# A change to a kernel

A Trainium2 kernel in Tile. Each change is traced through the code before it is run; then its result is given, and at the end why.

## The inputs

From the reference program:

~~~python
D_MODEL = 1024
BATCH = 1
SEQ = 1024
DEPTH = 1
GRID_W = 64
CTX_LEN = 256
LRU_WIDTH = 1280
LRU_BLOCKS = 16
LRU_BLOCK = LRU_WIDTH // LRU_BLOCKS
LRU_CONV = 4
LRU_C = 8.0
RWKV_HEAD = 64
RWKV_WIDTH = 1024
RWKV_HEADS = RWKV_WIDTH // RWKV_HEAD
LORA_W = 64
LORA_A = 64
LORA_G = 160
RWKV_IN = 3 * RWKV_WIDTH + 2 * LORA_W + 2 * LORA_A + LORA_G
N_IN = 2 * LRU_WIDTH + RWKV_IN + 2 * D_MODEL
D_FF = ((8 * D_MODEL // 3 + 255) // 256) * 256
RMS_EPS = 1e-6
GN_EPS = 64e-5
L2_EPS = 1e-12
kernel_name = 'hybrid_rglru_rwkv7_prefix_block'
~~~

The reference program's inputs, by name, type and shape:

~~~text
x: float32 [1, 1024, 1024]
c: float32 [1, 1024]
ctx: float32 [1, 256, 1024]
c_ctx: float32 [1024]
norm_mix_g: float32 [1, 1024]
norm_ffn_g: float32 [1, 1024]
w_mod: float32 [1, 1024, 6144]
b_mod: float32 [1, 6144]
w_in: float32 [1, 1024, 8096]
lru_conv_w: float32 [1, 2, 4, 1280]
lru_conv_b: float32 [1, 2, 1280]
lru_wa: float32 [1, 2, 16, 80, 80]
lru_ba: float32 [1, 2, 1280]
lru_wx: float32 [1, 2, 16, 80, 80]
lru_bx: float32 [1, 2, 1280]
lru_lambda: float32 [1, 2, 1280]
w_o_lru: float32 [1, 1280, 1024]
rwkv_mu: float32 [1, 2, 3488]
rwkv_w0: float32 [1, 2, 1024]
rwkv_w2: float32 [1, 2, 64, 1024]
rwkv_a0: float32 [1, 2, 1024]
rwkv_a2: float32 [1, 2, 64, 1024]
rwkv_g2: float32 [1, 160, 1024]
rwkv_k_k: float32 [1, 1024]
rwkv_k_a: float32 [1, 1024]
rwkv_r_k: float32 [1, 16, 64]
rwkv_ln_g: float32 [1, 1024]
rwkv_ln_b: float32 [1, 1024]
w_o_rwkv: float32 [1, 1024, 1024]
w_out: float32 [1, 1024, 1024]
w_ffn_in: float32 [1, 1024, 5632]
w_ffn_out: float32 [1, 2816, 1024]
norm_final_g: float32 [1024]
~~~

## The kernel

This version passes the check below. Parts that the changes do not touch are left out, as marked.

~~~python
import math
from contextlib import ExitStack
import concourse.bass as bass
import concourse.tile as tile
from concourse import mybir
from concourse._compat import with_exitstack
F32 = mybir.dt.float32
F32R = mybir.dt.float32r
AF = mybir.ActivationFunctionType
ALU = mybir.AluOpType
AX = mybir.AxisListType
PSUM = bass.MemoryType.PSUM
DRAM = bass.MemoryType.DRAM
P = 128
D = 1024
KD = D // P
SEQ = 1024
CTX = 256
T = SEQ + CTX
# ... lines 20 to 24 left out
NH = 16
NU = 2 * NH
NSTEP = T // 32
# ... lines 28 to 31 left out
NEGC0 = -C0
RMS_EPS = 1e-6
GN_EPS = 64e-5
L2_EPS = 1e-12
# ... lines 36 to 41 stand in the diff
    act_last = None
    def act(self, *a, **b):
        ins = self.nc.scalar.activation(*a, **b).ins
        if self.act_last is not None:
            self.tc.add_manual_dep(ins, self.act_last, NOSYNC, reason="table order")
        self.act_last = ins.name
def bcast(ap, axis, n):
    a = ap.unsqueeze(axis)
    shape = list(a.shape)
    shape[axis] = n
    return a.to_broadcast(shape)
def split(nc, hi, lo, src, eng=None):
    nc.scalar.copy(hi, src)
    (eng or nc.vector).tensor_tensor(lo, src, hi.bitcast(F32), ALU.subtract)
def split2(nc, hi, lo, src, eng=None):
    nc.vector.tensor_copy(hi, src)
    (eng or nc.vector).tensor_tensor(lo, src, hi.bitcast(F32), ALU.subtract)
def load_split(k, src, n, tag, eng=None):
    nc = k.nc
    raw = k.wpool.tile([P, n], F32, name="wraw_" + tag, tag="wraw", bufs=k.wbufs[0])
    k.wlast = nc.sync.dma_start(raw, src).ins.name
# ... lines 63 to 70 left out
def rstd_all(k, pool, psum, src, n, tag, bufs=2):
    nc = k.nc
    sq = pool.tile([P, KD, n], F32, name="sq_" + tag, tag="sq", bufs=bufs)
    nc.scalar.activation(sq, src, AF.Square)
    for m in (4, 2, 1):
        nc.gpsimd.tensor_tensor(sq[:, 0:m], sq[:, 0:m], sq[:, m:2 * m], ALU.add)
    ss = psum.tile([P, 512], F32, name="ss_" + tag, tag="ss", bufs=k.ssbufs)
    nc.tensor.matmul(ss[:, 0:n], k.ones, sq[:, 0], start=True, stop=True)
    rt = pool.tile([P, n], F32, name="rt_" + tag, tag="rt", bufs=2)
    nc.scalar.activation(rt, ss[:, 0:n], AF.Sqrt, bias=k.eps_rms, scale=1.0 / D)
    rs = pool.tile([P, n], F32, name="rs_" + tag, tag="rstd", bufs=5)
    nc.vector.reciprocal(rs, rt)
    return rs
def modulated(k, pool, src, rs, n, gs, sh, hi, lo, tag, aside=()):
    nc = k.nc
    for kk in range(KD):
        t = pool(kk) if callable(pool) else pool.tile([P, n], F32, name=f"mt_{tag}_{kk}", tag="mt", bufs=4)
        if kk in aside:
            nc.scalar.activation(t, src[:, kk], AF.Identity, scale=gs[:, kk:kk + 1])
# ... lines 90 to 94 left out
def in_order(k, dma):
    if k.dma_last is not None:
        k.tc.add_manual_dep(dma.ins, k.dma_last, NOSYNC, reason="order")
# ... lines 98 to 102 left out
    ps = psum.tile([P, 2, 2], F32, name=f"psmod{t}", tag="psmod", bufs=2)
# ... lines 104 to 133 left out
    k.ident = small(k, "ident", [P, P])
# ... lines 135 to 147 left out
def phase0_h(k):
    nc, A = k.nc, k.A
    with k.tc.tile_pool(name="p0", bufs=1) as pool, k.tc.tile_pool(name="ps0", bufs=1, space=PSUM) as ps:
        csb = silu_rows(k, pool, 2)
        xs, rs = {}, {}
# ... lines 153 to 163 left out
        sh = k.cpool.tile([P, 2, KD], F32, name="sh_mix")
# ... lines 165 to 170 left out
def inproj(k, m, ps, segs, mt=P, src=None):
    nc = k.nc
    src = k.A["w_in"][m] if src is None else src
# ... lines 174 to 192 left out
def phase_ux(k):
    nc = k.nc
    k.inbufs = 3
    with k.tc.tile_pool(name="pux", bufs=1) as pool, k.tc.tile_pool(name="psux", bufs=2, space=PSUM) as ps, \
            k.tc.tile_pool(name="pl1", bufs=1) as k.lpool1, k.tc.tile_pool(name="plru", bufs=4) as lp:
# ... lines 198 to 201 left out
        done = 0
        for m in range(10):
            outs = inproj(k, UX0 + m, k.psin, SEGS)
            u = pool.tile([P, T], F32, name=f"ux{m}", tag="ux")
# ... lines 206 to 213 left out
        fill = plain(k)
# ... lines 215 to 223 left out
                    zv = pool.tile([P, T], F32, name=f"zv{j}", tag="ux")
                    shift(k, zv, outs, V0 + j - R0)
                v_rows(k, pool, ps, zv, j)
        for _ in bg:
# ... lines 228 to 230 left out
NFILL = 15
# ... lines 232 to 236 left out
    for m, dst, i in jobs[start:]:
# ... lines 238 to 242 left out
def prio_next(k, g, off):
    with k.tc.high_priority(offset=off):
        next(g, None)
# ... lines 246 to 257 left out
    nc.scalar.activation(e, ab, AF.Exp, scale=-1.0)
# ... lines 259 to 279 left out
UQ = CTX + 3 + SEQ + 1
LGB = (4, 4, 3, 4)
LHB = 3
LDUP = 32
def lru_blocks(k, pool, ps):
# ... lines 285 to 290 left out
    def load(n):
        up = ups[n % NUP]
        for dst, src in ((slice(0, LB), slice(n * LB, (n + 1) * LB)), (slice(LB, P), slice(n * LB + LDUP, (n + 1) * LB))):
            nc.sync.dma_start(up[dst, 3:3 + CTX], k.ux_d[src, SEQ:T])
            nc.sync.dma_start(up[dst, 6 + CTX:6 + CTX + SEQ], k.ux_d[src, 0:SEQ])
        gw = pool.tile([P, 2, 2, 2, LB], F32R, name=f"gw{n}", tag="gw", bufs=2)
        for i in range(2):
            raw = pool.tile([P, 4 * LB], F32, name=f"gwr{n}_{i}", tag="gwr", bufs=1)
            nc.sync.dma_start(raw, k.A["lru_w"][n][:, i * 4 * LB:(i + 1) * 4 * LB])
            gf = gw[:, i].rearrange("p g d c -> p (g d c)")
            nc.scalar.copy(gf, raw)
            nc.gpsimd.tensor_scalar(raw, raw, k.lsel[:, 1:2], None, ALU.mult)
            nc.vector.scalar_tensor_tensor(gf, gf.bitcast(F32), k.lsel[:, 0:1], raw, ALU.mult, ALU.add)
        return up, gw
    def conv(n):
        up, gw = load(n)
        out = []
        for d in range(2):
            xc = pool.tile([P, UQ], F32, name=f"lxc{n}_{d}", tag="lxc", bufs=LGB[3])
# ... lines 310 to 347 left out
    nxt = conv(0)
    yield
    for n in range(LBLK):
        cur_, nxt = nxt, None
        if CEARLY and n + 1 < LBLK:
            nxt = conv(n + 1)
# ... lines 354 to 357 left out
        cur = []
        for d in range(2):
            xc = cur_[d][0]
# ... lines 361 to 364 left out
            for o in (0, 512):
                hl = parts(n, d, xc, o, 512)
# ... lines 367 to 373 left out
            hl = parts(n, d, xc, 1024, w)
# ... lines 375 to 383 left out
        for d in range(2):
            xc, r, gi, a = cur[d]
# ... lines 386 to 393 left out
        prev = cur
        if not CEARLY and n + 1 < LBLK:
            nxt = conv(n + 1)
# ... lines 397 to 409 left out
def shift(k, z, outs, m, base=0):
# ... lines 411 to 426 left out
    for n, mu, sh in (("cmu", k.mu, [P, 27]), ("cmu2", k.mu2, [LORA_G2, 1])):
# ... lines 428 to 442 left out
def kk_norm(k, pool, ps, zk, u, parts):
# ... lines 444 to 456 left out
    for o, n, j in parts:
        rx = k.prep.tile([P, 4, 2, 64], F32, name=f"krx{u}_{o}", tag="ksq", bufs=2)
        nc.scalar.copy(rx[:, 0:n // P], bcast(rr[:, o // P:o // P + n // P], 3, 64))
        pb = ps.tile([P, 512], F32, name=f"kpb{u}_{o}", tag="aux")
# ... lines 461 to 464 left out
def v_rows(k, pool, ps, zv, j):
    nc = k.nc
    for o, n in SEGS:
        nt = n // P
        vt = pool.tile([P, 4, P], F32, name=f"vt{j}_{o}", tag="vt")
        pv = ps.tile([P, 4, P], F32, name=f"pv{j}_{o}", tag="aux", bufs=1)
        for t in range(nt):
            nc.tensor.transpose(pv[:, t], zv[:, o + t * P:o + (t + 1) * P], k.ident)
        nc.scalar.copy(vt[:, 0:nt], pv[:, 0:nt])
        nc.sync.dma_start(k.v_d.rearrange("(t p) c -> p t c", p=P)[:, o // P:o // P + nt, j * P:(j + 1) * P], vt[:, 0:nt])
def step_of(d, c):
    lat = SEQ // 32
    c = c + 8 if c < lat else c - lat
    return c if d == 0 else (7 - c if c < 8 else 47 - c)
def steps(ap, d, c, n, by=1, base=0):
    a = step_of(d, c) - base
    return ap[a::(by if d == 0 else -by)][0:n]
def wkv_operands(k, pool, ps, u, zr, zk, kk, ws, bc):
# ... lines 483 to 486 left out
    def gates(i):
        j, o = place(i)
        sl = slice(o, o + n)
        wh, wl = ws(j)
        Gs, as_ = [], []
        for d in range(2):
            G = k.gpad[d][k.gturn % 2]
            lo_, hi_ = (0, 64) if d == 0 else (1, 65)
            pz = ps.tile([P, 2, n], F32, name=f"pz{j}_{o}_{d}", tag="pz", bufs=1)
            for g in range(2):
                for w in (wh, wl):
                    nc.tensor.matmul(pz[:, g], w[:, g, d], k.lora[g][d][:, sl], start=(w is wh), stop=(w is wl))
            k.act(G[:, :, lo_:hi_], pz[:, 0].rearrange("p (a b) -> p a b", b=64), AF.Sigmoid, bias=k.w0[:, d, j:j + 1])
            a = pool.tile([P, n], F32, name=f"av{j}_{o}_{d}", tag="av", bufs=4)
            k.act(a, pz[:, 1], AF.Sigmoid, bias=k.a0[:, d, j:j + 1])
            f = G.rearrange("p a b -> p (a b)")
# ... lines 503 to 506 left out
            Gs.append(G)
            as_.append(a)
        k.gturn += 1
        return Gs, as_
    def operands(i, Gs, as_):
        j, o = place(i)
# ... lines 513 to 535 stand in the diff
            (nc.gpsimd if 2 in POOLOPS else nc.vector).tensor_tensor(o16(kb, 0), c16(kd), c16(ep), ALU.mult)
            nc.vector.scalar_tensor_tensor(a, kk[:, sl], -1.0, a, ALU.mult, ALU.mult)
            (nc.gpsimd if 1 in POOLOPS else nc.vector).tensor_tensor(o16(kb, 1), c16(a), c16(ep), ALU.mult)
            for h in range(2):
                r = slice(64 * h, 64 * h + 64)
                s3 = lambda t: t.rearrange("p (e c s) -> p e c s", c=2, s=32)[r]
                e3 = lambda w: em[:, :, w].rearrange("p e (c s) -> p e c s", s=32)[r]
                nc.gpsimd.tensor_tensor(kr[r, :, :, h, 1], s3(kk[:, sl]), e3(inc), ALU.mult)
                if lat:
# ... lines 545 to 551 stand in the diff
            pt = ps.tile([P, 4, P], F32, name=f"pkt{j}_{o}_{d}", tag="aux")
            for e in range(4):
# ... lines 554 to 571 stand in the diff
            nc.gpsimd.tensor_tensor(kds[0], kds[0], zr[:, sl], ALU.mult)
            pbn = ps.tile([P, 2, 2], F32, name=f"pbn{j}_{o}", tag="aux")
            for t in range(2):
                nc.tensor.matmul(pbn[:, t], kds[0][:, t * P:(t + 1) * P], k.rkblk[:, j], start=True, stop=True)
            nc.vector.tensor_copy(k.bonus[:, o // P:o // P + 2, j], pbn)
    for grp in ((0, 1), (2, 3)):
        ready = [(i,) + gates(i) for i in grp]
        for r in ready:
            operands(*r)
            yield
def wkv_inverse(k, pool, u, bc):
    nc = k.nc
    ctx = u < 2
    bpt = pool.tile([P, 32, 32], F32, name=f"bp{u}", tag="bp", bufs=1)
    nc.vector.transpose(bpt[0:64], bc[0:64])
    nc.vector.transpose(bpt[64:P, :, ::-1], bc[64:P, ::-1, :])
# ... lines 588 to 590 left out
    yield
    for t in range(31):
# ... lines 593 to 597 left out
        if t % 8 == 7:
            yield
    xo = pool.tile([P, 32, 32], F32, name=f"xo{u}", tag="bp", bufs=1)
# ... lines 601 to 603 left out
    for g in range(4):
        d, c = g // 2, g % 2
        src = xo[32 * g:32 * g + 32]
# ... lines 607 to 615 stand in the diff
    nc = k.nc
    sub = lambda out, a, b: nc.vector.tensor_tensor(out, a, b.bitcast(F32), ALU.subtract)
    z, z2 = [pool.tile([mt, SEQ], F32, name=f"gd{mt}", tag="zr", bufs=2) for mt in (P, LORA_G2)]
    shift(k, z, inproj(k, GD0, pin, LAT), GD0 - R0)
    k.act(z, z, AF.Sigmoid)
    zh, zl = [pool.tile([P, SEQ], F32R, name="gz" + n, tag="km", bufs=2) for n in "hl"]
# ... lines 622 to 624 left out
    zs = pool.tile([P, SEQ], F32R, name="gzs", tag="bc", bufs=1)
    q = [slice(32 * i, 32 * i + 32) for i in range(4)]
# ... lines 627 to 634 left out
    for i in range(2):
        c = slice(i * 512, i * 512 + 512)
        gh, gl, gx = pool.tile([P, 512], F32R, name=f"g2h{i}", tag="kb", bufs=KBB), gl2[:, i], gx2[:, i]
# ... lines 638 to 645 left out
    for t in range(8):
        s = slice(t * P, (t + 1) * P)
        for c, (gh, gl, gx) in enumerate(gs):
            pg = (ps.tile([P, 512], F32, name=f"pgate{t}_{c}", tag="aux") if GAUX else pin.tile([P, 512], F32, name=f"pgate{t}_{c}", tag="in", bufs=k.inbufs))
# ... lines 650 to 656 stand in the diff
    nc = k.nc
    k.lora = []
    for g, m in enumerate((WD0, AD0)):
        outs = inproj(k, m, pin, SEGS)
        x = [cp.tile([P, T], F32R, name=f"lora{g}_{d}") for d in range(2)]
        for o, n, t in ((0, SEQ, "zr"), (SEQ, CTX, "av")):
# ... lines 663 to 666 left out
            c = slice(o, o + n)
            for d in range(2):
                a, b = [slice(64 * i, 64 * i + 64) for i in (d, 1 - d)]
# ... lines 670 to 672 left out
def phase_a2(k, hc):
    nc, A, tc = k.nc, k.A, k.tc
    k.inbufs = 3
    NUNIT = 2 + KD
    with tc.tile_pool(name="pprep", bufs=1) as k.prep, tc.tile_pool(name="pa2c", bufs=1) as cp, \
            tc.tile_pool(name="pa2", bufs=2) as pool, tc.tile_pool(name="psa2", bufs=2, space=PSUM) as ps, \
            ExitStack() as right:
# ... lines 680 to 690 stand in the diff
        k.gpad, k.gturn = [], 0
        for d in range(2):
            g = [cp.tile([P, 4, 65], F32, name=f"gpad{d}_{i}") for i in range(2)]
            for t in g:
                nc.gpsimd.memset(t[:, :, (64 if d == 0 else 0):][:, :, 0:1], 0.0)
            k.gpad.append(g)
        k.msk = cp.tile([P, 2, 64], F32, name="msk")
        nc.sync.dma_start(k.msk, A["wkv_mask"])
# ... lines 699 to 704 stand in the diff
                    invs.pop(0)
        def weights(j):
# ... lines 707 to 713 stand in the diff
            return ws[j]
        def prepare(u):
            zk = pool.tile([P, SEQ], F32, name=f"zk{u}", tag="zk", bufs=2)
# ... lines 717 to 726 left out
        fill = plain(k, NFILL)
        nd = FILLA
        for _ in range(FILLA):
            next(fill)
# ... lines 731 to 733 left out
                    return (b + (d - b) * (x - a) / (c - a)) * (26 - NFILL)
            return 26 - NFILL
        nxt = prepare(0)
# ... lines 737 to 742 stand in the diff
                    if u == 0:
# ... lines 744 to 759 stand in the diff
NEND = 1
SETV = 0
SETDVE = 0
XDVE = 40
XACT = 0
PACE = 1
MORE = (1, 2, 3)
NRD = 3
XPACE = 1
GNI = 1
# ... lines 770 to 794 stand in the diff
    return ap[i0:i1 + 1:i1 - i0] if i1 > i0 else ap[i0::i1 - i0][0:2]
# ... lines 796 to 896 stand in the diff
    nc, A = k.nc, k.A
    for q in range(2):
        sl = slice(q * 512, q * 512 + 512)
        hs = []
        for i in range(10):
            r = slice(i * P, (i + 1) * P)
# ... lines 903 to 912 left out
        for o in range(KD):
# ... lines 914 to 917 left out
            for c in (slice(0, 5 * P), slice(5 * P, 10 * P)):
# ... lines 919 to 923 left out
            for i in range(10):
                c = slice(i * P, (i + 1) * P)
                hi, lo = hs[i]
                for x, (w, h) in enumerate(((whi, hi), (whi, lo), (wlo, hi))):
                    ins = nc.tensor.matmul(p, w[:, c], h, start=(i + x == 0), stop=(i == 9 and x == 2)).ins
                    if k.pe_after is not None:
                        k.tc.add_manual_dep(ins, k.pe_after, NOSYNC, reason="pace")
                        k.pe_after = None
                    yield 1
            nc.vector.tensor_tensor(g, p, g, ALU.mult)
            nc.sync.dma_start(k.t1_d[o * P:(o + 1) * P, sl], g)
FILL0 = 0
LASTN = 2
CTXP = 8
CTXO = 1500
SETO = 1000
TAIL = 45
FILLAT = (3, 7)
COPYD = (1, 3)
CTXW = 1
POOLOPS = (0,)
# ... lines 945 to 989 stand in the diff
            k.pe_after = k.pe_last
            if next(fill, 0) == 0:
                break
        k.pe_after = None
def adaln_rest(k):
    nc, A = k.nc, k.A
    csb = k.gnp.tile([P, D], F32, name="csb1", tag="rows", bufs=2)
    nc.sync.dma_start(csb, bcast(A["c_rows"][0], 0, P))
    nc.scalar.activation(csb, csb, AF.Silu)
    for t in range(16, 48):
        wm = k.gnp.tile([P, D], F32, name=f"wmr{t}", tag="big", bufs=GBUFS)
        ins = nc.sync.dma_start(wm, A["w_modT"][t - 8]).ins
        pace(k, ins)
        nc.vector.scalar_tensor_tensor(wm, wm, 1.0, csb, ALU.mult, ALU.mult, accum_out=k.modv[:, t, 0:1])
        nc.vector.tensor_tensor(k.modv[:, t, 0:1], k.modv[:, t, 0:1], k.bmod[:, t:t + 1], ALU.add)
        yield
HALVES = ((2, 3, 4, 5), (0, 1, 6, 7))
HSEGS = (((256, 0, 512),), ((0, 0, 256), (768, 256, 256)))
def half_load(k, half, dst, src, paced=False):
    for t, c, w in HSEGS[half]:
        ins = k.nc.sync.dma_start(dst[..., c:c + w], src[..., t:t + w]).ins
        if paced:
            pace(k, ins)
def pace(k, ins):
    k.tc.add_manual_dep(ins, k.wlast, NOSYNC, reason="pace")
def norms(k, pool, ps):
    k.lng, k.lnb = [pool.tile([P, D], F32, name="c_" + n, tag="rows", bufs=2) for n in ("lng", "lnb")]
    k.nc.sync.dma_start(k.lng, k.A["rwkv_ln_g"])
    k.nc.sync.dma_start(k.lnb, k.A["rwkv_ln_b"])
    for tb, last in ((3, 27), (4, 27), (2, 31), (5, 31), (1, 35), (6, 35)):
        while k.step < last:
            yield
        yield from group_norm(k, pool, ps, tb)
GBUFS = 7
def group_norm(k, pool, ps, tb, out=None):
    nc = k.nc
    tok = slice(tb * P, (tb + 1) * P)
    half = 0 if tb in HALVES[0] else 1
    col = HALVES[half].index(tb) * P
    big = lambda nm: pool.tile([P, NH, 64], F32, name=f"{nm}{tb}", tag="big", bufs=GBUFS)
    sm = lambda nm: pool.tile([P, NH], F32, name=f"{nm}{tb}", tag=nm, bufs=1)
    flat = lambda t: t.rearrange("p a i -> p (a i)")
    y, v, g = big("gy"), big("gv"), big("gg")
    y1 = k.c1p.tile([P, NH, 64], F32, name="gy1_7") if tb == 7 else big("gy1")
    for t, src in ((v, k.v_d), (g, k.gate_d), (y, k.y_d[0]), (y1, k.y_d[1])):
        nc.sync.dma_start(flat(t), src[tok])
    yield
    nc.gpsimd.tensor_tensor(v, v, bcast(k.bonus[:, tb].rearrange("p j h -> p (j h)"), 2, 64), ALU.mult)
# ... lines 1038 to 1043 left out
    s, s2, rt, rs = sm("gs"), sm("gs2"), sm("grt"), sm("grs")
# ... lines 1045 to 1077 left out
def proj(k, ps, name, w, nk, xs, n=512):
    nc = k.nc
    p = ps.tile([P, 512], F32, name=name, tag="mm", bufs=5)
# ... lines 1081 to 1089 left out
def rwkv_out(k, half, rhl, mhl, back, ready):
    nc, pool = k.nc, k.c1p
    for o in range(KD):
        w = ready.pop(0) if ready else rwkv_weight(k, half, o)
        rows = slice(o * P, (o + 1) * P)
# ... lines 1095 to 1111 left out
def phase_c1(k):
# ... lines 1113 to 1118 left out
        for _ in range(n):
            while gens and next(gens[0], 0) == 0:
                gens.pop(0)
    with tc.tile_pool(name="c1p", bufs=1) as k.c1p:
# ... lines 1123 to 1151 left out
    k.sh = nrm.tile([P, KD], F32, name="sh_ffn")
# ... lines 1153 to 1156 left out
def modt(k, box, kk, tag):
    if kk % 4 == 0:
        box[0] = k.gnp.tile([P, 4, 256], F32, name=f"mt_{tag}_{kk}", tag="big", bufs=GBUFS)
# ... lines 1160 to 1169 left out
def rstd(k, ss, tag):
    rt = k.gnp.tile([P, 256], F32, name="rt_" + tag, tag="rt", bufs=1)
    k.nc.scalar.activation(rt, ss, AF.Sqrt, bias=k.eps_rms, scale=1.0 / D)
    rs = k.gnp.tile([P, 256], F32, name="rs_" + tag, tag="rstd", bufs=2)
    k.nc.vector.reciprocal(rs, rt)
    return rs
def ffn_norm(k, half):
    h = pieces(k, f"h{half}", "hb", 4)
    for s in range(2):
        sl, ho = slice(half * 512 + s * 256, half * 512 + s * 256 + 256), slice(s * 256, s * 256 + 256)
        rs = rstd_x1(k, sl, f"f{half}_{s}")
# ... lines 1181 to 1189 left out
def phase_c2(k):
    nc, A, tc = k.nc, k.A, k.tc
    with tc.tile_pool(name="pc2f", bufs=2) as pool:
# ... lines 1193 to 1205 left out
        for f0, nf in FGROUPS:
            ah, al = pieces(k, f"a{f0}", "ha", 2)
            wout = lambda o, x="": load_split(k, A["w_ffn_out"][o][:, f0 * P:(f0 + nf) * P], nf * P, f"fo{f0}_{o}" + x)
            for i, q in [(i, q) for i in range(nf) for q in range(2)] if f0 else FIRST:
                if q == 0 or (f0 == 0 and i < NQ):
                    ws = win(f0 + i, f"_{q}")
                up(f0 + i, i, ws, q, ah, al)
                if q and (i or f0):
                    for _ in range(MORE[2]):
                        next(k.mod, None)
            if f0 + nf < KF:
                for o in range(KD):
                    w = wout(o)
                    for q in range(2):
                        down(o, q * 512, 512, w, nf, ah, al, f0)
            else:
                wh, wl = pieces(k, "fol", "hb", 4)
                for o in range(KD):
                    raw = k.wpool.tile([P, nf * P], F32, name=f"wraw_l{o}", tag="wraw", bufs=k.wbufs[0])
                    nc.sync.dma_start(raw, A["w_ffn_out"][o][:, f0 * P:])
                    split(nc, wh[:, o, 0:nf * P], wl[:, o, 0:nf * P], raw)
                for c, n in LASTC:
                    ss = k.ps2.tile([P, 512], F32, name=f"ss_o{c}", tag="ss", bufs=2)
                    for o in range(KD):
                        down(o, c, n, (wh[:, o], wl[:, o]), nf, ah, al, f0)
                        x = k.x1[:, o, c:c + n]
                        sq = k.gnp.tile([P, 512], F32, name=f"sq_o{c}_{o}", tag="big", bufs=GBUFS)
                        nc.scalar.activation(sq[:, 0:n], x, AF.Square)
                        nc.tensor.matmul(ss[:, 0:n], k.ones, sq[:, 0:n], start=(o == 0), stop=(o == KD - 1))
                        nc.scalar.activation(x, x, AF.Identity, scale=k.gfin[:, o:o + 1])
                    phase_out(k, c, n, ss)
def phase_out(k, c0, n, ss):
    nc = k.nc
    for c in range(c0, c0 + n, 256):
        rs = rstd(k, ss[:, c - c0:c - c0 + 256], f"o{c}")
        t0 = (256, 512, 0, 768)[c // 256]
        for q in range(OUTQ):
            m = KD // OUTQ
            xn = k.gnp.tile([P, 4, 256], F32, name=f"xo{c}_{q}", tag="big", bufs=GBUFS)[:, 0:m]
            (nc.gpsimd if q in OUTP else nc.vector).tensor_tensor(xn, k.x1[:, m * q:m * q + m, c:c + 256], bcast(rs, 1, m), ALU.mult)
            nc.sync.dma_start(k.out.rearrange("(k p) t -> p k t", p=P)[:, m * q:m * q + m, t0:t0 + 256], xn)
def scratch(k):
# ... lines 1248 to 1250 left out
    k.lru_d = t("lru_d", [LRU, SEQ])
    k.uy_d = t("uy_d", [LRU, SEQ])
    k.gl_d = t("gl_d", [D, SEQ])
    k.gr_d = t("gr_d", [D, SEQ])
# ... lines 1255 to 1265 stand in the diff
def tile_hybrid_block(ctx: ExitStack, tc: tile.TileContext, A, out, stop=None, dump=None):
    k = Ctx()
    k.tc, k.nc, k.A, k.out = tc, tc.nc, A, out
    pool = lambda *a, **b: ctx.enter_context(tc.tile_pool(*a, **b))
    k.cpool = pool(name="cpool", bufs=1)
    k.dpool = pool(name="dpool", bufs=1, space=DRAM)
    scratch(k)
    def end(name, **arrs):
        if dump is not None and stop == name:
# ... lines 1275 to 1279 left out
    with ExitStack() as ha, ExitStack() as hc:
        k.hpool = hp = ha.enter_context(tc.tile_pool(name="hpool", bufs=1))
        cp = hc.enter_context(tc.tile_pool(name="hcp", bufs=1, side="right"))
        k.h = [[p.tile([P, KD, n], F32R, name=f"h{n}{x}") for x in ("hi", "lo")] for p, n in ((hp, SEQ), (cp, CTX))]
        k.wpool = ha.enter_context(tc.tile_pool(name="wpool", bufs=2))
# ... lines 1285 to 1287 left out
        k.evp = ha.enter_context(tc.tile_pool(name="evp", bufs=1))
        k.psin = ha.enter_context(tc.tile_pool(name="psin", bufs=1, space=PSUM))
        phase_ux(k)
        if end("ux", ux=k.ux_d):
# ... lines 1292 to 1294 left out
        if end("a2", gate=k.gate_d, v=k.v_d, kr=k.kr_d, bonus=k.bonus, pd=k.pd_d):
            return
    k.root = ctx
    k.gnbufs = 1
    phase_b(k)
    if end("b", y=k.y_d, lruh=k.lru_d, uy=k.uy_d, gl=k.gl_d, gr=k.gr_d):
# ... lines 1301 to 1305 left out
    k.ps = pool(name="psc", bufs=1, space=PSUM)
    k.ps2 = pool(name="psd", bufs=1, space=PSUM)
    k.gnbufs = k.ssbufs = 1
    phase_c1(k)
    if end("c1", x1=k.x1):
# ... lines 1311 to 1413 left out
~~~

## The check

Each version is built for the chip and then run in the instruction-level simulator with its race detector on. The run must end, and the outputs must be finite and agree with the reference within bounds. A version can fail by a data race, a semaphore race, a deadlock, NaN or inf, wrong values, a read of memory that it has not written, or a refusal by the build. The simulator fills memory that was never written with NaN and refuses most reads of bytes that still belong to an earlier tile. Tile gives a tile its slot at its first write; tiles of one tag take their slots in the order in which the code first writes them, while other ready work may be reordered; a deadlock over slots is found when the kernel is built.

## Change 1, to the kernel above

~~~diff
--- before.py
+++ after.py
@@ -36,6 +36,8 @@
 LAT = ((0, 512), (512, 512))
 CTXS = ((SEQ, CTX),)
 SEGS = LAT + CTXS
+GROUPS = ((0, 1), (1, 1), (2, 2))
+GROUP_OF = [g for g, (_, nq) in enumerate(GROUPS) for _ in range(2 * nq)]
 UX0, UY0, R0, K0, V0, WD0, AD0, GD0, GL0, GR0 = 0, 10, 20, 28, 36, 44, 45, 46, 47, 55
 NOSYNC = mybir.DependencyInfo(mybir.DependencyClass.NoSync, mybir.DependencyReason.DATA)
 class Ctx:
@@ -513,23 +515,25 @@
         lat = o < SEQ
         base = 8 if lat else 0
         s0 = o // 64
+        gr = GROUP_OF[j]
+        jl = j - 2 * GROUPS[gr][0]
         sl = slice(i * n, i * n + n)
         tl = lambda nm, d, b=4: pool.tile([P, n], F32, name=f"{nm}{j}_{o}_{d}", tag=nm, bufs=b)
         kds, kms = [], []
         for d in range(2):
             G, a = Gs[d], as_[d]
             ex, inc = (slice(1, 65), slice(0, 64)) if d == 0 else (slice(0, 64), slice(1, 65))
-            ep = tl("ep", d)
+            ep = tl("ep", d, EPB)
             k.act(ep.rearrange("p (a b) -> p a b", b=64), G[:, :, ex], AF.Exp, scale=NEGC0)
-            em = pool.tile([P, 4, 65], F32, name=f"em{j}_{o}_{d}", tag="em", bufs=4)
+            em = pool.tile([P, 4, 65], F32, name=f"em{j}_{o}_{d}", tag="em", bufs=EPB)
             k.act(em, G, AF.Exp, scale=C0)
-            k.act(k.pdec[:, d, s0:s0 + 4, j], G[:, :, 0 if d == 0 else 64], AF.Exp, scale=NEGC0)
+            k.act(k.pdec[:, d, j, s0:s0 + 4], G[:, :, 0 if d == 0 else 64], AF.Exp, scale=NEGC0)
             kd = tl("kd%d" % d, d, 2)
             nc.scalar.activation(kd, a, AF.Identity, bias=k.ka1[:, j:j + 1], scale=k.ka[:, j:j + 1])
             (nc.gpsimd if 0 in POOLOPS else nc.vector).tensor_tensor(kd, kd, zk[:, sl], ALU.mult)
             kds.append(kd)
             kb = pool.tile([P, 4, 2, 2, 32], F32, name=f"kb{j}_{o}_{d}", tag="kb", bufs=KBB)
-            kr = k.krs[k.krn % 3]
+            kr = k.krs[k.krn % NKR]
             k.krn += 1
             c16 = lambda t: t.rearrange("p (a b) -> p a b", b=32)
             o16 = lambda t, x: t[:, :, :, x].rearrange("p e c s -> p (e c) s")
@@ -545,7 +549,7 @@
                     nc.gpsimd.tensor_tensor(kr[r, :, :, h, 0], s3(zr[:, sl]), e3(ex), ALU.mult)
                 else:
                     nc.gpsimd.memset(kr[r, :, :, h, 0].rearrange("p e c s -> p (e c) s"), 0.0)
-                nc.sync.dma_start(steps(k.kr_d[not lat], d, o // 32, 8, 1, base)[:, :, d * NH + 2 * j + h].rearrange("s p f -> p s f"),
+                nc.sync.dma_start(steps(k.kr_d[gr][not lat], d, o // 32, 8, 1, base)[:, :, d, 2 * jl + h].rearrange("s p f -> p s f"),
                                   kr[r, :, :, h].rearrange("p e c x s -> p (e c) (x s)"))
             km = pool.tile([P, 4, 2, P], F32, name=f"km{j}_{o}_{d}", tag="km", bufs=2)
             kmh = km.rearrange("p e x (h i) -> p e x h i", h=2)
@@ -554,18 +558,18 @@
                 nc.tensor.transpose(pt[:, e], kb[:, e].rearrange("p c x s -> p (c x s)"), k.ident)
             nc.scalar.copy(km[:, :, 0], pt)
             kms.append((km, kmh, kb, kr))
-        pm = ps.tile([P, 2, 4, 2, 64], F32, name=f"pm{j}_{o}", tag="pm", bufs=1)
         for d, (km, kmh, kb, kr) in enumerate(kms):
+            pm = ps.tile([P, 4, 2, 64], F32, name=f"pm{j}_{o}_{d}", tag="pm", bufs=1)
             for e in range(4):
                 for c in range(2):
-                    nc.tensor.matmul(pm[64 * c:64 * c + 64, d, e].rearrange("p h f -> p (h f)"), kb[:, e, c].rearrange("p x s -> p (x s)"),
+                    nc.tensor.matmul(pm[64 * c:64 * c + 64, e].rearrange("p h f -> p (h f)"), kb[:, e, c].rearrange("p x s -> p (x s)"),
                                      kr[:, e, c].rearrange("p h x s -> p (h x s)"), start=True, stop=True)
             for c in range(2):
                 g = slice(64 * d + 32 * c, 64 * d + 32 * c + 32)
-                nc.scalar.copy(bc[g, :, 4 * i:4 * i + 4].rearrange("s t e h -> s e h t"), pm[64 * c + 32:64 * c + 64, d, :, :, 32:64])
-            nc.vector.tensor_tensor(kmh[:, :, 1], pm[:, d], bcast(bcast(k.msk[:, d], 1, 2), 1, 4), ALU.mult)
+                nc.scalar.copy(bc[g, :, 4 * i:4 * i + 4].rearrange("s t e h -> s e h t"), pm[64 * c + 32:64 * c + 64, :, :, 32:64])
+            nc.vector.tensor_tensor(kmh[:, :, 1], pm, bcast(bcast(k.msk[:, d], 1, 2), 1, 4), ALU.mult)
             for c in range(2):
-                nc.sync.dma_start(steps(k.kbm_d[not lat], d, o // 32 + c, 4, 2, base)[:, :, d * KD + j].rearrange("e r x f -> r e (x f)"),
+                nc.sync.dma_start(steps(k.kbm_d[gr][not lat], d, o // 32 + c, 4, 2, base)[:, :, d, jl].rearrange("e r x f -> r e (x f)"),
                                   km[64 * c:64 * c + 64].rearrange("p e x f -> p e (x f)"))
         if lat:
             nc.gpsimd.tensor_tensor(kds[0], kds[0], kds[1], ALU.add)
@@ -607,9 +611,10 @@
         for i in range(4 if ctx else 1):
             jj = 4 * u + i if ctx else u - 2
             ne = 4 if ctx else 16
-            rows = (k.xc_d if ctx else k.x_d)[64 * d + 32 * ((jj % 4) // 2):][0:32].rearrange("p s f -> s p f")
-            f0 = (jj // 4) * 128 + (jj % 2) * 64
-            dst = steps(rows, d, (32 if ctx else 0) + c, ne, 2, 0 if ctx else 8)[:, :, f0:f0 + 64].rearrange("e p f -> p e f")
+            gr = GROUP_OF[jj]
+            jl = jj - 2 * GROUPS[gr][0]
+            rows = k.x_d[gr][ctx][64 * d + 32 * (jl % 2):][0:32, jl // 2].rearrange("p s f -> s p f")
+            dst = steps(rows, d, (32 if ctx else 0) + c, ne, 2, 0 if ctx else 8).rearrange("e p f -> p e f")
             nc.sync.dma_start(dst, src[:, 2 * ne * i:2 * ne * (i + 1)].rearrange("p (e h) t -> p e (h t)", h=2))
     yield
 def gate(k, pool, pin, ps):
@@ -650,7 +655,7 @@
             for i, (x, g) in enumerate(((zh, gh), (zh, gl), (zl, gh), (zs, gx))):
                 nc.tensor.matmul(pg, x[:, s], g, start=(i == 0), stop=(i == 3))
             for h, tag in enumerate(("ep", "em")):
-                e = pool.tile([P, 260], F32, name=f"gate{t}_{c}_{h}", tag=tag, bufs=4)[:, 0:256]
+                e = pool.tile([P, 260], F32, name=f"gate{t}_{c}_{h}", tag=tag, bufs=EPB)[:, 0:256]
                 nc.scalar.copy(e, pg[:, h * 256:h * 256 + 256])
                 nc.sync.dma_start(k.gate_d[s, c * 512 + h * 256:][:, 0:256], e)
 def lora_inputs(k, cp, pool, pin):
@@ -680,11 +685,11 @@
         pin = k.psin
         k.c2pool = cp
         a2_consts(k)
-        k.pdec = cp.tile([P, 2, 20, KD], F32, name="pdec")
+        k.pdec = cp.tile([P, 2, KD, 20], F32, name="pdec")
         k.reset = cp.tile([P, 261], F32, name="reset")
         nc.gpsimd.memset(k.reset, 1.0)
         nc.gpsimd.memset(k.reset[:, ::65], 0.0)
-        k.krs, k.krn = [cp.tile([P, 4, 2, 2, 2, 32], F32, name=f"krs{i}") for i in range(3)], 0
+        k.krs, k.krn = [cp.tile([P, 4, 2, 2, 2, 32], F32, name=f"krs{i}") for i in range(NKR)], 0
         for t in k.krs:
             for h in range(2):
                 nc.gpsimd.memset(t[64 * h:64 * h + 64, :, :, 1 - h], 0.0)
@@ -699,6 +704,8 @@
         lora_inputs(k, cp, pool, pin)
         gate(k, pool, pin, ps)
         invs, ws = [], {}
+        k.turn = 0
+        chains, cdue = [], 0
         def turn(n):
             for _ in range(n):
                 while invs and next(invs[0], 0) == 0:
@@ -707,7 +714,7 @@
             if j not in ws:
                 raw = k.wpool.tile([P, 512], F32, name=f"lwr{j}_{len(ws)}", tag="wraw", bufs=2)
                 nc.sync.dma_start(raw, A["lora_w"][j])
-                w = [pool.tile([P, 2, 2, P], F32R, name=f"lw{x}{j}", tag="lw" + x, bufs=2) for x in "hl"]
+                w = [pool.tile([P, 2, 2, P], F32R, name=f"lw{x}{j}", tag="lw" + x, bufs=1) for x in "hl"]
                 split2(nc, *[t.rearrange("p g d c -> p (g d c)") for t in w], raw)
                 ws.clear()
                 ws[j] = w
@@ -737,6 +744,23 @@
         for u in range(NUNIT):
             cur = nxt
             bc = pool.tile([P, 32, 16, 2], F32, name=f"bc{u}", tag="bc", bufs=1)
+            if u == QPOOL:
+                qp = right.enter_context(tc.tile_pool(name="qp", bufs=1, side="right"))
+                qt = None
+            if u in QSTART:
+                for x in chains:
+                    for _ in x:
+                        pass
+                u0, cn, cdue = u, 0, 0
+                g = QSTART[u][0]
+                def psum(nm, s):
+                    if s == 0 and nm == "u" and not hasattr(k, "qps"):
+                        k.qps = ps.tile([P, 512], F32, name="qps", tag="qps", bufs=1)
+                    o, n = {"u": (0, 2), "x": (128, 2), "py": (128, 2), "pn": (256, 4)}[nm]
+                    return k.qps[:, o:o + 64 * n].rearrange("p (v f) -> p v f", f=64)
+                c = Chain(k, g, qp, QRING, psum, qt)
+                qt = c.tiles
+                chains = [c.steps()]
             for i, _ in enumerate(wkv_operands(k, pool, ps, u, *cur, weights, bc)):
                 if i == 0 and u + 1 < NUNIT:
                     nxt = prepare(u + 1)
@@ -744,16 +768,29 @@
                         hc.close()
                         ip = right.enter_context(tc.tile_pool(name="pinv", bufs=1, side="right"))
                 turn(2 if u + 1 < NUNIT else LASTN)
+                if chains:
+                    cdue += 161 / QSTART[u0][1]
+                    while cn < cdue:
+                        prio_next(k, chains[-1], QOFF)
+                        cn += 1
                 while nd < due(4 * u + i + 1):
                     next(fill, None)
                     nd += 1
             turn(100)
             invs.append(wkv_inverse(k, ip, u, bc.rearrange("p t a b -> p t (a b)")))
             turn(1)
-            if u == 1:
-                nc.sync.dma_start(k.pd_d[1], k.pdec[:, :, 16:20].rearrange("p d e j -> p d (e j)"))
+            if u > 1 and (u == NUNIT - 1 or GROUP_OF[u - 1] != GROUP_OF[u - 2]):
+                g = GROUP_OF[u - 2]
+                q0, nq = GROUPS[g]
+                nc.sync.dma_start(k.pd_d[g], k.pdec[:, :, 2 * q0:2 * q0 + 2 * nq])
+        for x in chains:
+            for _ in x:
+                pass
         turn(100)
-        nc.sync.dma_start(k.pd_d[0], k.pdec[:, :, 0:16].rearrange("p d e j -> p d (e j)"))
+NKR = 2
+EPB = 3
+QPOOL = 4
+QOFF = 0
 FILLA = 0
 FPTS = ((0, 0), (38, 1), (40, 1))
 UT = 0
@@ -770,25 +807,11 @@
 GAUX = 1
 EVB = 2
 NRING = 3
+QRING = 2
+YSB = 2
+PNB = 2
+QSTART = {5: (0, 8), 7: (1, 12)}
 ORDER = ([8, 9] + list(range(8)), [9, 8] + list(range(7, -1, -1)))
-def wkv_setup(k):
-    nc, bp = k.nc, k.bp
-    z = lambda n, sh: bp.tile(sh, F32, name=n)
-    k.ska = [z(f"ska{i}", [P, NU, 64]) for i in range(NRING)]
-    k.skb = [z(f"skb{i}", [P, NU, 64]) for i in range(NRING)]
-    for i, t in enumerate(k.ska):
-        nc.scalar.copy(t[0:64], bcast(k.ident[0:64, 0:64], 1, NU))
-    if not UT:
-        k.xbd = [z(f"xbd{i}", [P, 8, 4, 32]) for i in range(2)]
-        for t in k.xbd:
-            (nc.vector if SETDVE & 2 else nc.gpsimd).memset(t, 0.0)
-    k.tvu = [[z(f"tvu{a}_{i}", [P, 2, 8, 64]) for i in range(2)] for a in range(2)]
-    k.pb = z("pb", [P, 2, 20, KD])
-    for i, e in ((1, slice(16, 20)), (0, slice(0, 16))):
-        for d in range(2):
-            nc.sync.dma_start(k.pb[64 * d:64 * d + 64, :, e].rearrange("p h e j -> p h (e j)"),
-                              k.pd_d[i][:, d].rearrange("(h p) f -> p h f", p=64))
-    k.xc = {}
 def chunk(s, d):
     return ORDER[d][s // 4], (s % 4 if d == 0 else 3 - s % 4)
 def pair(ap, i0, i1):
@@ -796,101 +819,118 @@
 def chunk_id(s, d):
     b, c = chunk(s, d)
     return 4 * b + c
-def new_tvu(k, s, a):
-    nc = k.nc
-    src = pair(k.v_d.rearrange("(c s) f -> c s f", s=32), chunk_id(s, 0), chunk_id(s, 1))
-    t = k.tvu[a][s % 2]
-    nc.sync.dma_start(t[64:96].rearrange("p d h i -> p d (h i)"), src[:, :, a * 512:a * 512 + 512].rearrange("d s f -> s d f"))
-    return t
-def wkv_load(k, s):
-    nc = k.nc
-    ska, skb = k.ska[s % NRING], k.skb[s % NRING]
-    if s % 4 == 0:
-        xc = k.bpool.tile([P, 4, 2, 4, 32], F32, name=f"xc{s}", tag="xc", bufs=2)
-        nc.sync.dma_start(xc.rearrange("p n a v t -> p (n a v t)"), (k.x_d[:, s - 8:s - 4] if s >= 8 else k.xc_d[:, s:s + 4]).rearrange("p s f -> p (s f)"))
-        k.xc[s // 4] = xc
-    lat, c = s >= 8, s - 8 if s >= 8 else s
-    nc.sync.dma_start(skb[0:64].rearrange("p u f -> p (u f)"), k.kr_d[not lat][c].rearrange("r u f -> r (u f)"))
-    for x, t in ((1, skb), (0, ska)):
-        nc.sync.dma_start(t[64:P].rearrange("p (u h) f -> p u (h f)", h=2), k.kbm_d[not lat][c][:, :, x])
-def wkv_chain(k, a):
-    nc, pool, ps = k.nc, k.bpool, k.psb
-    def mm(*a, **b):
-        k.pe_last = nc.tensor.matmul(*a, **b, start=True, stop=True).ins.name
-    def copy(out, src):
-        (nc.vector.tensor_copy if k.turn % 5 in COPYD else nc.scalar.copy)(out, src)
-        k.turn += 1
-    unit = lambda d, i: d * NH + a * 8 + i
-    units = [(v, g, slice(32 * g, 32 * g + 32), g // 2, (g % 2) * 4 + v) for v in range(4) for g in range(4)]
-    def outputs(s, tvu):
-        if s < 8:
-            return
-        skb = k.skb[s % NRING]
-        py = k.psb2.tile([P, 4, 64], F32, name=f"py{s}_{a}", tag="py", bufs=1)
-        for v, g, gr, d, i in units:
-            mm(py[gr, v], skb[:, unit(d, i), 0:32], tvu[:, d, i])
-        ys = k.op.tile([P, 256], F32, name=f"ys{s}_{a}", tag="ys", bufs=4)
-        copy(ys, py.rearrange("p v i -> p (v i)"))
+class Chain:
+    def __init__(self, k, g, pool, ring, psum, tiles=None):
+        nc = k.nc
+        self.k, self.g, self.pool, self.ring, self.psum = k, g, pool, ring, psum
+        self.q0, self.nq = GROUPS[g]
+        self.nh = nh = 4 * self.nq
+        if tiles is None:
+            z = lambda n, sh: pool.tile(sh, F32, name=f"{n}_{g}")
+            sk = [z(f"sk{i}", [P, 2, 2, nh, 64]) for i in range(ring)]
+            for t in sk:
+                nc.scalar.copy(t[0:64, 0], bcast(bcast(k.ident[0:64, 0:64], 1, nh), 1, 2))
+            xb = [z(f"xb{i}", [P, 2 * self.nq, 4, 32]) for i in range(2)]
+            for t in xb:
+                nc.gpsimd.memset(t, 0.0)
+            tvu = [z(f"tvu{i}", [P, 2, nh, 64]) for i in range(2)]
+            for t in tvu:
+                nc.gpsimd.memset(t[96:P], 0.0)
+            pb = z("pb", [P, 2, 2 * self.nq, 20])
+            tiles = sk, xb, tvu, pb
+        self.tiles = tiles
+        self.sk, self.xb, self.tvu, self.pb = tiles
         for d in range(2):
-            r = 32 * chunk_id(s, d)
-            for h in range(2):
-                g = 2 * d + h
-                c = a * 512 + h * 256
-                nc.sync.dma_start(k.y_d[d, r:r + 32, c:c + 256], ys[32 * g:32 * g + 32])
-    cur, nxt, prev = None, new_tvu(k, 0, a), None
-    for t in k.tvu[a]:
-        (nc.vector if a < SETV else nc.gpsimd).memset(t[96:P], 0.0)
-    for s in range(NSTEP):
-        ska, skb = k.ska[s % NRING], k.skb[s % NRING]
-        if not UT:
-            xb = k.xbd[s % 2]
-        if a == 0 and not UT:
+            nc.sync.dma_start(self.pb[64 * d:64 * d + 64].rearrange("p h j e -> p h (j e)"),
+                              k.pd_d[g][:, d].rearrange("(h p) j e -> p h (j e)", p=64))
+        self.xc = {}
+        for s in range(ring):
+            self.load(s)
+    def load(self, s):
+        k, nc = self.k, self.k.nc
+        sk = self.sk[s % self.ring]
+        lat, c = s >= 8, s - 8 if s >= 8 else s
+        if s % 4 == 0:
+            xc = self.pool.tile([P, self.nq, 4, 64], F32, name=f"xc{self.g}_{s}", tag="xc", bufs=2)
+            nc.sync.dma_start(xc, k.x_d[self.g][not lat][:, :, c:c + 4])
+            self.xc[s // 4] = xc
+        nc.sync.dma_start(sk[0:64, 1], k.kr_d[self.g][not lat][c])
+        for x in range(2):
+            nc.sync.dma_start(sk[64:P, x].rearrange("p d (u h) f -> p (d u) (h f)", h=2), k.kbm_d[self.g][not lat][c][:, :, :, x].rearrange("p d u f -> p (d u) f"))
+    def new_tvu(self, s):
+        k, c = self.k, slice(self.q0 * 256, self.q0 * 256 + self.nh * 64)
+        src = pair(k.v_d.rearrange("(c s) f -> c s f", s=32), chunk_id(s, 0), chunk_id(s, 1))
+        t = self.tvu[s % 2]
+        k.nc.sync.dma_start(t[64:96].rearrange("p d h i -> p d (h i)"), src[:, :, c].rearrange("d s f -> s d f"))
+        return t
+    def steps(self):
+        k, nc, pool, nh, nq = self.k, self.k.nc, self.pool, self.nh, self.nq
+        nv = 2 * nq
+        def mm(*a, **b):
+            k.pe_last = nc.tensor.matmul(*a, **b, start=True, stop=True).ins.name
+        def copy(out, src):
+            (nc.vector.tensor_copy if k.turn % 5 in COPYD else nc.scalar.copy)(out, src)
+            k.turn += 1
+        units = [(v, g, slice(32 * g, 32 * g + 32), g // 2, v // 2 * 4 + (g % 2) * 2 + v % 2) for v in range(nv) for g in range(4)]
+        def outputs(s, tvu):
+            if s < 8:
+                return
+            sk = self.sk[s % self.ring]
+            py = self.psum("py", s)
+            for v, g, gr, d, i in units:
+                mm(py[gr, v], sk[:, 1, d, i, 0:32], tvu[:, d, i])
+            ys = pool.tile([P, nq, P], F32, name=f"ys{self.g}_{s}", tag="ys", bufs=YSB)
+            copy(ys.rearrange("p q f -> p (q f)"), py.rearrange("p v i -> p (v i)"))
+            for d in range(2):
+                r = 32 * chunk_id(s, d)
+                for b in range(2):
+                    g = 2 * d + b
+                    dst = k.y_d[d, r:r + 32, self.q0 * 256:(self.q0 + nq) * 256].rearrange("t (q b f) -> t q b f", b=2, f=P)[:, :, b]
+                    nc.sync.dma_start(dst, ys[32 * g:32 * g + 32])
+        cur, nxt, prev = None, self.new_tvu(0), None
+        for s in range(NSTEP):
+            sk, xb = self.sk[s % self.ring], self.xb[s % 2]
             for g in range(4):
                 gr = slice(32 * g, 32 * g + 32)
-                (nc.scalar.copy if s < XACT else nc.vector.tensor_copy if s < XDVE else nc.gpsimd.tensor_copy)(xb[gr, :, g], k.xc[s // 4][gr, s % 4].rearrange("p a v t -> p (a v) t"))
-        prev, tvu = cur, nxt
-        cur = tvu
-        ahead = lambda: new_tvu(k, s + 1, a) if s + 1 < NSTEP else None
-        if a == 1:
-            nxt = ahead()
-        t = ps.tile([P, 2, 4, 64], F32, name=f"ru{s}_{a}", tag="ru", bufs=2)
-        seen = slice(0 if s else 64, P)
-        for v, g, gr, d, i in units:
-            mm(t[gr, 0, v], skb[seen, unit(d, i), 32:64], tvu[seen, d, i])
-        r = pool.tile([P, 4, 64], F32, name=f"rs{s}_{a}", tag="rs", bufs=2)
-        copy(r, t[:, 0])
-        yield
-        if a == 0:
+                nc.vector.tensor_copy(xb[gr, :, g].rearrange("p (q h) t -> p q h t", h=2), self.xc[s // 4][gr, :, s % 4].rearrange("p q (h t) -> p q h t", h=2))
+            prev, cur = cur, nxt
+            tvu = cur
+            t = self.psum("u", s)
+            seen = slice(0 if s else 64, P)
+            for v, g, gr, d, i in units:
+                mm(t[gr, v], sk[seen, 1, d, i, 32:64], tvu[seen, d, i])
+            r = pool.tile([P, nv, 64], F32, name=f"rs{self.g}_{s}", tag="rs", bufs=1)
+            copy(r, t)
+            yield
             if s > 0:
                 outputs(s - 1, prev)
-            nxt = ahead()
+                k.step = s - 1
+                if s - 1 + self.ring < NSTEP:
+                    self.load(s - 1 + self.ring)
+            nxt = self.new_tvu(s + 1) if s + 1 < NSTEP else None
             yield
-        for v, g, gr, d, i in units if UT else ():
-            mm(t[gr, 1, v], k.xc[s // 4][gr, s % 4, a, v], r[gr, v])
-        for v in range(0 if UT else 4):
-            mm(t[:, 1, v], xb[:, a * 4 + v].rearrange("p a b -> p (a b)"), r[:, v])
-        for g in range(4):
-            copy(tvu[96:P, g // 2, g % 2 * 4:g % 2 * 4 + 4], t[32 * g:32 * g + 32, 1])
-        yield
-        if nxt is not None:
-            pn = (k.psb2 if a and s >= 8 else ps).tile([P, 8, 64], F32, name=f"pn{s}_{a}", tag="pn", bufs=1)
-            for i in range(8):
+            t = self.psum("x", s)
+            for v in range(nv):
+                mm(t[:, v], xb[:, v].rearrange("p a b -> p (a b)"), r[:, v])
+            for g in range(4):
+                dst = tvu[96:P, g // 2].rearrange("p (q b h) f -> p q b (h f)", b=2, h=2)[:, :, g % 2]
+                copy(dst, t[32 * g:32 * g + 32].rearrange("p (q h) f -> p q (h f)", h=2))
+            yield
+            if nxt is not None:
+                pn = self.psum("pn", s)
+                for i in range(nh):
+                    for d in range(2):
+                        mm(pn[64 * d:64 * d + 64, i], sk[0 if s else 64:P, 0, d, i], tvu[0 if s else 64:P, d, i])
                 for d in range(2):
-                    mm(pn[64 * d:64 * d + 64, i], ska[0 if s else 64:P, unit(d, i)], tvu[0 if s else 64:P, d, i])
-            for d in range(2):
-                h = slice(64 * d, 64 * d + 64)
-                nt = nxt[0:64, d]
-                if s % 2 == 0:
-                    copy(nt, pn[h])
-                else:
-                    b1, c1 = chunk(s + 1, d)
-                    pv = k.pb[h, :, b1 * 2 + c1 // 2, a * 4:a * 4 + 4].rearrange("p h j -> p j h")
-                    nc.vector.tensor_tensor(nt.rearrange("p (j h) i -> p j h i", h=2), pn[h].rearrange("p (j h) i -> p j h i", h=2), bcast(pv, 3, 64), ALU.mult)
-        yield
-        if a == 1:
-            outputs(s, tvu)
+                    h = slice(64 * d, 64 * d + 64)
+                    nt = nxt[0:64, d]
+                    if s % 2 == 0:
+                        copy(nt, pn[h])
+                    else:
+                        b1, c1 = chunk(s + 1, d)
+                        pv = self.pb[h, :, :, b1 * 2 + c1 // 2].rearrange("p h j -> p j h")
+                        nc.vector.tensor_tensor(nt.rearrange("p (j h) i -> p j h i", h=2), pn[h].rearrange("p (j h) i -> p j h i", h=2), bcast(pv, 3, 64), ALU.mult)
             yield
-    if a == 0:
         outputs(NSTEP - 1, cur)
         yield
 def lru_out(k, pool, ps):
@@ -945,45 +985,35 @@
 def phase_b(k):
     tc = k.tc
     k.gnp = k.root.enter_context(tc.tile_pool(name="gnp", bufs=1, side="right"))
-    with tc.tile_pool(name="bp", bufs=1) as k.bp, tc.tile_pool(name="olp", bufs=1) as op, \
-            tc.tile_pool(name="psc1", bufs=1, space=PSUM) as k.psb, tc.tile_pool(name="psc2", bufs=1, space=PSUM) as k.psb2, \
+    with tc.tile_pool(name="bp", bufs=1) as bp, tc.tile_pool(name="olp", bufs=1) as op, \
+            tc.tile_pool(name="psc1", bufs=1, space=PSUM) as psa, tc.tile_pool(name="psc2", bufs=1, space=PSUM) as psb, \
             tc.tile_pool(name="pso", bufs=1, space=PSUM) as pso:
-        k.bpool = k.bp
-        k.op = op
         fill = lru_out(k, op, pso)
         k.pe_after = None
-        done = 0
-        for _ in range(FILL0):
-            next(fill)
+        box = [None]
+        def psum(nm, s):
+            if nm == "u":
+                box[0] = psa.tile([P, 2, 4, 64], F32, name=f"ru{s}", tag="ru", bufs=2)
+            if nm in "ux":
+                return box[0][:, "ux".index(nm)]
+            if nm == "pn":
+                return psa.tile([P, 8, 64], F32, name=f"pn{s}", tag="pn", bufs=PNB)
+            return psb.tile([P, 4, 64], F32, name=f"py{s}", tag="py", bufs=1)
         with tc.high_priority(offset=SETO):
-            wkv_setup(k)
-            for s in range(NRING):
-                wkv_load(k, s)
-        k.turn = 0
-        halves = [wkv_chain(k, a) for a in range(2)]
-        for s in range(NSTEP + 1):
-            for i, a in enumerate((0, 0, 1, 0, 1, 1, 0, 1)):
-                if s == 0 and i in (2, 4) or s == NSTEP and i not in (1, 2, 4):
-                    continue
-                if s < CTXP:
-                    prio_next(k, halves[a], CTXO)
-                else:
-                    next(halves[a])
-                if i == 4 and s - 1 + NRING < NSTEP:
-                    wkv_load(k, s - 1 + NRING)
-                if i == 4:
-                    k.step = s - 1
-                if i == 4 and s == 28:
-                    back = norms(k, k.gnp, pso)
-                if (s, i) >= (28, 4):
+            ch = Chain(k, 2, bp, NRING, psum)
+        done, n, k.step = 0, 0, -1
+        back = None
+        for _ in ch.steps():
+            n += 1
+            k.pe_after = k.pe_last
+            while done < (480 - TAIL) * n / (4 * NSTEP + 1):
+                next(fill, None)
+                done += 1
+            k.pe_after = None
+            if k.step >= 27:
+                back = back or norms(k, k.gnp, pso)
+                for _ in range(2):
                     next(back, None)
-                k.pe_after = k.pe_last
-                if i in FILLAT:
-                    at = s + (FILLAT.index(i) + 1) / len(FILLAT)
-                    while done < (480 - FILL0 - TAIL) * (at + CTXW * min(at, 8)) / (NSTEP + 8 * CTXW):
-                        next(fill, None)
-                        done += 1
-                k.pe_after = None
         for _ in back:
             pass
         while True:
@@ -1255,11 +1285,11 @@
     k.gate_d = t("gate_d", [SEQ, D])
     k.rw_d = t("rw_d", [2, 2, P, KD, 512])
     k.v_d = t("v_d", [T, D])
-    k.kr_d = [t(f"kr{i}_d", [n, 64, NU, 64]) for i, n in enumerate((NSTEP - 8, 8))]
-    k.kbm_d = [t(f"kbm{i}_d", [n, 64, NH, 2, P]) for i, n in enumerate((NSTEP - 8, 8))]
-    k.xc_d = t("xc_d", [P, 8, 256])
-    k.x_d = t("x_d", [P, NSTEP - 8, 256])
-    k.pd_d = [t(f"pd{i}_d", [P, 2, n * KD]) for i, n in enumerate((16, 4))]
+    per = lambda nm, sh: [[t(f"{nm}{g}_{i}_d", sh(n, nq)) for i, n in enumerate((NSTEP - 8, 8))] for g, (_, nq) in enumerate(GROUPS)]
+    k.kr_d = per("kr", lambda n, nq: [n, 64, 2, 4 * nq, 64])
+    k.kbm_d = per("kbm", lambda n, nq: [n, 64, 2, 2 * nq, 2, P])
+    k.x_d = per("x", lambda n, nq: [P, nq, n, 64])
+    k.pd_d = [t(f"pd{g}_d", [P, 2, 2 * nq, 20]) for g, (_, nq) in enumerate(GROUPS)]
     k.t1_d = t("t1_d", [D, SEQ])
     k.y_d = t("y_d", [2, SEQ, D])
 @with_exitstack
~~~

### Trace

1. The diff in order.
- Constants: `GROUPS`, and `GROUP_OF` = [0,0,1,1,2,2,2,2].
- `operands`: `ep`/`em` use EPB=3, `pdec` becomes [P,2,KD,20], `krs` has NKR=2 slots, `kr_d`/`kbm_d` are per group, and `pm` becomes one [P,4,2,64] tile per d.
- `wkv_inverse`: `x_d[gr][ctx]` replaces `xc_d`/`x_d`.
- `gate`: EPB. `weights`: `lwh`/`lwl` go to bufs 1.
- Unit loop: `qp` pool at u=4, chains at u=5 and u=7, PSUM tag `qps`, `pd_d` stores per group.
- `Chain` replaces `wkv_setup`, `wkv_load` and `wkv_chain`.
- `phase_b`: one chain for group 2, `pn` with 2 bufs, new pacing of `fill` and `norms`.
- `scratch`: per-group DRAM tiles.

2. Does each head reach the right place? For j=3, gr=1 and jl=3-2=1. `kr_d[1][i]` is [n,64,2,4,64], and index `d, 2*jl+h` gives heads 2,3. `kbm_d` [n,64,2,2,2,P] at `d, jl` leaves [4,64,2,128], matching `e r x f`. For j=7, gr=2 and jl=3, so heads 6,7 of 8. All are inside bounds.

3. Is the x layout consistent? The writer uses row `64*d + 32*(jl%2)` and column block `jl//2`, so with jl=2q+b the partition group is g=2d+b. `rows` is still turned to `s p f` before `steps`, which slices dim 0. `xb` block v is 2q+h. The head is 2*jl+h = 4q+2b+h, and `units` computes `v//2*4 + (g%2)*2 + v%2`, the same. The `tvu` write view `(q b h)` at `g%2` agrees. The y column is q0*256+256q+128b+64h, which is the head times 64. The index map closes.

4. pdec and pb: `k.pdec[:, d, j, s0:s0+4]` is [P,4] from G [P,4]. The store slices [P,2,2nq,20], equal to `pd_d[g]`. `pb` is [P,2,2nq,20], read at `b1*2+c1//2`, at most 9*2+1=19. The sides match.

5. Is `pd_d[g]` written before it is read? At u=3, GROUP_OF[2]=1 differs from GROUP_OF[1]=0, so group 0 is stored. At u=5 group 1 is stored. At u=9 the first operand of `or` is true, so GROUP_OF[8] is not evaluated, and group 2 is stored. Units 0 and 1 filled columns 16:20 for every j; units 2 and 3 filled 0:16 for j=0,1. Chain 0 starts at u=5, chain 1 at u=7, group 2 in phase_b. The order holds.

6. Is `x_d` complete? The inverse of u=3 is appended at the end of u=3 and drained in u=4, before chain 0. The inverse of u=5 is drained in u=6, before chain 1. The last `turn(100)` drains u=9. Context parts came from units 0 and 1. Every read follows its writer, and Tile tracks these DRAM tiles.

7. Ring of 2: init loads steps 0 and 1. At s=1, after u(1), `outputs(0)` returns and `load(2)` overwrites slot 0, whose last reader pn(0) is earlier. At s=20, `outputs(19)` reads slot 1, then `load(21)` rewrites it. At s=39, 38+2=40 is not loaded, and slot 1 keeps step 39 for the final output. `xc` loads: step 4's at s=3, step 8's at s=7; xc0 was last read at the start of s=3. Two slots suffice. With NRING=3 the xc8 load comes at s=6, still later.

8. Are unwritten bytes read? At s=0 `seen` is 64:P: rows 64:96 of `tvu` come by DMA, 96:P from the memset, sk 64:P from the loads. `pn` at s=0 uses the same rows. `sk[0:64,0]` is identity, `sk[0:64,1]` is kr. `xb` is cleared in full and its diagonal copied. Chain 1 inherits the `tiles`: the identity is never overwritten, off-diagonal zeros stay, and stale finite rows 96:P of `tvu` meet the same columns as at every step s≥2, where step s-2's values stand there. No new kind of read arises.

9. `qps`: one bank, u in 0:128, x/py in 128:256, pn in 256:512. In step s the order is u, copy r, py(s-1), copy ys, x, copies, pn. Does py overwrite x(s-1)? Its copies precede in program order and the WAR is tracked. Could ScalarE read u while TensorE writes py in the same bank? Tile serializes different engines in one bank of a tensor. Every matmul is start and stop alone, so the bit clearing that the Trainium skill's "PSUM — Partial Sum Buffer" states for `first_mm` destroys no partial sum.
Row tiles: at s=0 u and pn use rows 64:127, x uses all 128. These overlap in the array, so they are not disjoint row tiles running side by side, and the x matmuls wait on r.

10. Banks in phase_a2: `pz` 1, `aux` 2, `pm` 2→1, `qps` +1, `in` 3, so 8. In phase_b `ru` 2, `pn` 2, `py` 1 replace `ru` 2, `pn` 1+1, `py` 1. Both totals are unchanged.

11. Reduced buffers: `krs` with 2 slots: d=0 and d=1 of one i fill both, pm reads both, the next i rewrites afterwards, ordered by tracking. `ep`/`em` die within their own d. `lwh`/`lwl` are read in `gates`, all earlier than the next `weights` split. `pm` of d=0 has its copies and product before d=1's first matmul. `rs` with one slot is read by x before the next u copy. `av` still holds 4. Could one of these form a slot cycle? Each successor's first write follows all predecessor readers in code order, so none appears.

12. SBUF: `qp` takes 8192+2048+4096+320+2048+1024+512 = 18240 B before padding. Saved: 4096 (krs), about 2080 (ep, em), 4096 (lw), together about 10.2 KiB. `hcp`, with 2*8 KiB of `k.h` context tiles, is closed before `pinv` and `qp` open, so the old peak on the right side may absorb the rest. The full total is in lines left out and cannot be formed. Phase_b shrinks: 48 KiB of ska/skb become 24 KiB.

13. Counts: `steps` yields 4 per step and once at the end, 161. Units 5 and 6 give 8 turns, 7 to 9 give 12, and `next(g, None)` tolerates exhaustion. In phase_b `k.step` reaches 27 after `outputs(27)`. Block 3 of d=1 is steps 24 to 27, so `norms` reads written y. The final value 38 exceeds 35, so `for _ in back` ends. `fill` makes 480 yields; 435 are paced.

14. Pool nesting: `qp` enters `right` after `pinv` and leaves first, before `gnp` opens. The removed names `k.bp`, `k.op`, `k.psb` and `k.xc_d` appear in no printed reader.

15. Weighing: no printed line yields a race, stale read or wrong index. The riskiest new access is the shared `qps` bank, closed by Tile's same-bank serialization and the code order of copies before overwrites. The remaining risk is SBUF room at u=4. The forecast is a pass.

Verdict before the run: it passes the check (chance of passing: 79 in 100).

### Result

The version passed the check.

## Why change 1 passed

A near version produced NaN or inf:

~~~text
NonfiniteError: y_d_90 has 65536 nan elements, 50%
~~~

From that version to this one:

~~~diff
--- before.py
+++ after.py
@@ -1002,5 +1002,5 @@
         with tc.high_priority(offset=SETO):
             ch = Chain(k, 2, bp, NRING, psum)
-        done, n = 0, 0
+        done, n, k.step = 0, 0, -1
         back = None
         for _ in ch.steps():
~~~

The easiest place to break is the gate `if k.step >= 27:` in `phase_b`. `Chain.steps` sets `k.step = s - 1`, and the chains that `phase_a2` now runs leave it at 38. The line `done, n, k.step = 0, 0, -1` clears that. `norms` then starts only after `outputs(27)`. Token block 3 is complete by then: d=0 writes it in steps 20 to 23, d=1 in steps 24 to 27.

The near version has `done, n = 0, 0`. There 38 passes the gate after the chain's first yield, and also the first `while k.step < last`. `group_norm` therefore issues its `y_d` load before the group 2 stores. Groups 0 and 1 had already written columns 0 to 511; group 2 owns 512 to 1023. One load of 128 tokens by 1024 columns is 131072 elements, and the missing half is 65536, exactly the message's count and 50%.

The rule comes from the code and the check: dependencies follow the order in which accesses are written, so a load written before its producer is not made to wait for it, and unwritten memory is NaN.

The other risks close too: `qps` has its copies before each overwrite, the two-slot ring loads after its last reader, and each `pd_d[g]` is stored before its chain.

On a chip. No chip run of this version is shown, and a pass in the simulator leaves that open.

The trace in hindsight. The forecast was right, but the deciding point was only half traced. Step 13 says "In phase_b `k.step` reaches 27 after `outputs(27)`". That is true, yet it never notes the 38 left by `phase_a2` or the reset to -1, without which the gate opens at once. Step 15 names `qps` as the riskiest access; the near run points to the `y_d` read. Step 12 is false in "together about 10.2 KiB": 4096 + 2080 + 4096 is 10272 B, about 10.0 KiB. Its 18240 B sum recounts correctly. The pass settles the SBUF doubt, which rested on left-out lines, and step 8's stale `tvu` rows in the simulator.

To carry over. When a change makes a generator run in an earlier phase, check every shared progress counter it leaves behind, and that a gate comparing that counter is reset before the later phase reads it.
